# # Moving the low-half split of the first eight weight pieces from VectorE to GpSimd, with the semaphore counts renumbered

A Trainium2 kernel in raw Bass, reviewed for correctness before it was run.

## The reference

~~~python
import math
import jax, jax.numpy as jnp
from jax import lax
import numpy as np
D_MODEL = 2048
BATCH = 1
SEQ = 256
DEPTH = 1
N_META = 16
MIX_WIDTH = D_MODEL
POOL_WIDTH = MIX_WIDTH // 2
CONV_WIDTH = MIX_WIDTH - POOL_WIDTH
POOL_WINDOWS = (2, 4, 8, 16)
N_POOL_GROUPS = len(POOL_WINDOWS)
POOL_GROUP_DIM = POOL_WIDTH // N_POOL_GROUPS
CONV_HEADS = 8
CONV_KSIZE = 31
IN_WIDTH = POOL_WIDTH + 2 * CONV_WIDTH
PEER_HEADS = 8
PEER_NKEYS = 128
PEER_EXPERTS = PEER_NKEYS * PEER_NKEYS
PEER_QDIM = 256
PEER_HALF = PEER_QDIM // 2
PEER_TOPK = 16
PEER_ROWS = 16
RMS_EPS = 1e-6
LN_EPS = 1e-5
kernel_name = "hymba_pool_conformer_peer_block"
def rms_norm(x, g):
    xf = x.astype(jnp.float32)
    y = xf * lax.rsqrt(jnp.mean(xf * xf, axis=-1, keepdims=True) + RMS_EPS)
    return (y * g.astype(jnp.float32)).astype(x.dtype)
def layer_norm(x, g, b):
    xf = x.astype(jnp.float32)
    mu = jnp.mean(xf, axis=-1, keepdims=True)
    xc = xf - mu
    var = jnp.mean(xc * xc, axis=-1, keepdims=True)
    y = xc * lax.rsqrt(var + LN_EPS) * g.astype(jnp.float32) + b.astype(jnp.float32)
    return y.astype(x.dtype)
def causal_multiscale_pool(xp):
    T = xp.shape[1]
    xf = xp.astype(jnp.float32)
    c0 = jnp.concatenate([jnp.zeros_like(xf[:, :1]), jnp.cumsum(xf, axis=1)], axis=1)
    t = jnp.arange(T, dtype=jnp.int32)
    win = jnp.array(POOL_WINDOWS, dtype=jnp.int32)
    lo = jnp.maximum(t[:, None] + 1 - win[None, :], 0)
    g_idx = jnp.arange(N_POOL_GROUPS, dtype=jnp.int32)[None, :]
    window_sum = c0[:, 1:] - c0[:, lo, g_idx]
    count = (t[:, None] + 1 - lo).astype(jnp.float32)
    mean = window_sum / count[None, :, :, None]
    return (mean - xf).astype(xp.dtype)
def causal_depthwise_conv(x, w, b):
    C = x.shape[-1]
    K = w.shape[0]
    y = lax.conv_general_dilated(
        x, w[:, None, :], window_strides=(1,), padding=[(K - 1, 0)],
        dimension_numbers=("NWC", "WIO", "NWC"), feature_group_count=C)
    return y + b
def peer_ffn(xn, wq, keys, down, up):
    B, T, D = xn.shape
    q = (xn @ wq).reshape(B, T, PEER_HEADS, 2, PEER_HALF)
    s = jnp.einsum("bthpd,hpnd->bthpn", q, keys).astype(jnp.float32)
    sv, si = lax.top_k(s, PEER_TOPK)
    cand_score = (sv[..., 0, :, None] + sv[..., 1, None, :]).reshape(B, T, PEER_HEADS, PEER_TOPK * PEER_TOPK)
    cand_idx = (si[..., 0, :, None] * PEER_NKEYS + si[..., 1, None, :]).reshape(B, T, PEER_HEADS, PEER_TOPK * PEER_TOPK)
    top_score, pos = lax.top_k(cand_score, PEER_TOPK)
    expert_idx = jnp.take_along_axis(cand_idx, pos, axis=-1)
    gate = jax.nn.softmax(top_score, axis=-1).astype(xn.dtype)
    R = B * T
    nb = R // PEER_ROWS
    def block(args):
        xb, ib, gb = args
        u = jnp.take(down, ib, axis=0)
        hidden = jnp.einsum("rd,rhkd->rhk", xb, u)
        act = gb * jax.nn.gelu(hidden, approximate=False)
        v = jnp.take(up, ib, axis=0)
        return jnp.einsum("rhk,rhkd->rd", act, v)
    out = lax.map(block, (xn.reshape(nb, PEER_ROWS, D),
                          expert_idx.reshape(nb, PEER_ROWS, PEER_HEADS, PEER_TOPK),
                          gate.reshape(nb, PEER_ROWS, PEER_HEADS, PEER_TOPK)))
    return out.reshape(B, T, D)
def setup_inputs(seed: int = 0) -> dict:
    key = jax.random.key(seed)
    ks = jax.random.split(key, 20)
    f32 = jnp.float32
    D, L = D_MODEL, DEPTH
    def nrm(k, shape, scale):
        return jax.random.normal(k, shape, f32) * scale
    return {
        "x": nrm(ks[0], (BATCH, SEQ, D), 1.0),
        "meta_tokens": nrm(ks[1], (N_META, D), 1.0),
        "mix_norm_g": 1.0 + nrm(ks[2], (L, D), 0.02),
        "w_in": nrm(ks[3], (L, D, IN_WIDTH), D ** -0.5),
        "pool_w": nrm(ks[4], (L, N_POOL_GROUPS, POOL_GROUP_DIM, POOL_GROUP_DIM), POOL_GROUP_DIM ** -0.5),
        "pool_scale": 1.0 + nrm(ks[5], (L, POOL_WIDTH), 0.02),
        "conv_dw_w": nrm(ks[6], (L, CONV_KSIZE, CONV_WIDTH), CONV_KSIZE ** -0.5),
        "conv_dw_b": nrm(ks[7], (L, CONV_WIDTH), 0.02),
        "conv_ln_g": 1.0 + nrm(ks[8], (L, CONV_WIDTH), 0.02),
        "conv_ln_b": nrm(ks[9], (L, CONV_WIDTH), 0.02),
        "conv_pw_w": nrm(ks[10], (L, CONV_WIDTH, CONV_WIDTH), CONV_WIDTH ** -0.5),
        "conv_pw_b": nrm(ks[11], (L, CONV_WIDTH), 0.02),
        "w_out": nrm(ks[12], (L, MIX_WIDTH, D), MIX_WIDTH ** -0.5),
        "ffn_norm_g": 1.0 + nrm(ks[13], (L, D), 0.02),
        "peer_wq": nrm(ks[14], (L, D, PEER_HEADS * PEER_QDIM), D ** -0.5),
        "peer_keys": nrm(ks[15], (L, PEER_HEADS, 2, PEER_NKEYS, PEER_HALF), PEER_HALF ** -0.5),
        "peer_down": nrm(ks[16], (L, PEER_EXPERTS, D), D ** -0.5),
        "peer_up": nrm(ks[17], (L, PEER_EXPERTS, D), 0.5),
        "final_norm_g": 1.0 + nrm(ks[18], (D,), 0.02),
    }
def reference(x, meta_tokens, mix_norm_g, w_in, pool_w, pool_scale, conv_dw_w, conv_dw_b,
              conv_ln_g, conv_ln_b, conv_pw_w, conv_pw_b, w_out, ffn_norm_g, peer_wq,
              peer_keys, peer_down, peer_up, final_norm_g):
    B = x.shape[0]
    meta = jnp.broadcast_to(meta_tokens[None].astype(x.dtype), (B, N_META, D_MODEL))
    h = jnp.concatenate([meta, x], axis=1)
    T = h.shape[1]
    for l in range(DEPTH):
        hn = rms_norm(h, mix_norm_g[l])
        proj = hn @ w_in[l]
        xp = proj[..., :POOL_WIDTH]
        xa = proj[..., POOL_WIDTH:POOL_WIDTH + CONV_WIDTH]
        xg = proj[..., POOL_WIDTH + CONV_WIDTH:]
        pooled = causal_multiscale_pool(xp.reshape(B, T, N_POOL_GROUPS, POOL_GROUP_DIM))
        ya = jnp.einsum("btgc,gcd->btgd", pooled, pool_w[l]).reshape(B, T, POOL_WIDTH) * pool_scale[l]
        glu = xa * jax.nn.sigmoid(xg)
        cv = causal_depthwise_conv(glu, conv_dw_w[l], conv_dw_b[l])
        cv = jax.nn.silu(layer_norm(cv, conv_ln_g[l], conv_ln_b[l]))
        yb = cv @ conv_pw_w[l] + conv_pw_b[l]
        h = h + jnp.concatenate([ya, yb], axis=-1) @ w_out[l]
        h = h + peer_ffn(rms_norm(h, ffn_norm_g[l]), peer_wq[l], peer_keys[l], peer_down[l], peer_up[l])
    h = rms_norm(h, final_norm_g)
    return h[:, N_META:]
_drawn_inputs = setup_inputs
def setup_inputs(seed=0):
    import zlib
    import numpy as np
    out = dict(_drawn_inputs(seed))
    spreads = {}
    factors = {}
    for name, (base, spread) in spreads.items():
        noise = np.random.default_rng([zlib.crc32(name.encode()), seed]).standard_normal(out[name].shape)
        drawn = base * np.exp(spread * noise) if base else spread * noise
        out[name] = __import__('jax').numpy.asarray(drawn.astype(out[name].dtype))
    for name, factor in factors.items():
        out[name] = (out[name] * factor).astype(out[name].dtype)
    return out
~~~

## The kernel before

This version passed the check below.

Parts that the change does not touch are left out, as marked.

~~~python
from contextlib import ExitStack
import concourse.bass as bass
from concourse import mybir
P = 128
F32 = mybir.dt.float32
F32R = mybir.dt.float32r
BF16 = mybir.dt.bfloat16
U32 = mybir.dt.uint32
ALU = mybir.AluOpType
ACT = mybir.ActivationFunctionType
AX = mybir.AxisListType
D = 2048
KD = D // P
META, SEQ = 16, 256
T = META + SEQ
TT = SEQ // P
W = 1024
CT = W // P
TAPS = 31
PAD = TAPS - 1 - META
WINDOWS = (2, 4, 8, 16)
HEADS, TOPK, NKEYS = 8, 16, 128
SLOTS = HEADS * TOPK
RMS_EPS, LN_EPS = 1e-6, 1e-5
LOWEST = -3.4028235e38
CHUNK = 1024
PROJ_TILES = 3 * CT
C_CONV = 4 * CT
C_PROJ = 2 * PROJ_TILES
C_PW = CT
C_POOL = 2
C_OUT = 2 * KD
C_WQ = 2 * KD
FRONT = C_PROJ + C_PW + C_POOL + C_OUT + C_WQ
RAW = 4
PIECE = CHUNK // 2
SPLIT = 8
Q_PW = 2 * (C_PROJ - C_CONV)
Q_POOL = Q_PW + 2 * C_PW
Q_OUT = Q_POOL + 2 * C_POOL
Q_WQ = Q_OUT + 2 * C_OUT
Q_DOWN = Q_WQ + 2 * C_WQ
PIECES_WQ = 2 * C_WQ
UP0 = FRONT + 2 * NKEYS
HALF = NKEYS // 2
TOK = 4
PARTS = 3
PLAIN_TILES = 32
ROUTE_TILE = 24
CONV_OPS = TAPS + 1
RANK_OPS = 32
RANK_READ = (6, 16)
TAIL_OPS = 19
STEPS = SEQ // TOK
WARM = 13
V_MIX, V_PS, V_DW, V_DB, V_LG, V_LB, V_PB, V_FFN = 0, 16, 24, 272, 280, 288, 296, 304
V_COLS = 320
def bass_hymba_peer_block(nc, hT_d, x_d, front_d, down_d, up_d, keys_d, vec_d, fg_d, out_d):
    spill_d = nc.dram_tensor("residual", (P, TT, D), F32, kind="Internal").ap()
    base = nc.sbuf_base + (-nc.sbuf_base) % 64
    top = [base]
    def at(name, shape, dt, offset):
        return nc.alloc_sbuf_tensor_at(name, shape, dt, offset=offset)
    def place(name, shape, dt):
        n = 2 if dt == BF16 else 4
        for s in shape[1:]:
            n *= s
        offset = top[0]
        top[0] += n + (-n) % 32
        return at(name, shape, dt, offset), offset
    gated, o_gated = place("gated", [P, NKEYS, SEQ], F32)
    raw, o_raw = place("raw", [P, RAW, CHUNK], F32)
    wh, _ = place("wh", [P, SPLIT, PIECE], F32R)
    wl, _ = place("wl", [P, SPLIT, PIECE], F32R)
# ... lines 75 to 93 left out
    def early(name, shape, offset, dt=F32):
        return at(name, shape, dt, o_gated + offset)
    hn = early("hn", [P, KD, T], 0)
    glu = early("glu", [P, CT, PAD + T], 17408)
# ... lines 98 to 126 left out
    cand_left = early("cand_left", [P, TT, TOPK * TOPK], 84992)
    topv = early("topv", [P, TT, HEADS, TOPK], 87040)
    pos = early("pos", [P, TT, HEADS, TOPK], 88064, U32)
    pos_u = early("pos_u", [P, 2, TT * SLOTS], 89088, U32)
    pos_f = early("pos_f", [P, 2, TT * SLOTS], 91136)
    route = early("route", [P, 3, TT, SLOTS], 93184)
    norm = early("norm", [P, 2, TT * HEADS], 96256)
    match = early("match", [P, SLOTS, TOPK], 120832)
    res2 = at("res2", [P, TT, D], F32, o_xl)
    fg = at("fg", [P, D], F32, o_xh)
    junk2 = at("junk2", [P, D], F32, o_xh + 8192)
    outb = at("outb", [P, TT, D], F32, o_raw)
    ctx = ExitStack()
    ps = ctx.enter_context(nc.psum_tensor("ps", [P, 8, 512], F32))
    def sem(name):
        return ctx.enter_context(nc.semaphore(name))
    s_hT = [sem(f"hT_loaded{g}") for g in range(4)]
    s_raw = [sem(f"raw_loaded{s}") for s in range(RAW)]
    s_vec, s_x, s_keys, s_fg, s_res2 = sem("vec_loaded"), sem("x_loaded"), sem("keys_loaded"), sem("fg_loaded"), sem("res2_loaded")
    s_spill, s_out = sem("residual_spilled"), sem("out_stored")
    ones_ready, iota_ready, pad_ready, ident_ready = sem("ones_ready"), sem("iota_ready"), sem("pad_ready"), sem("ident_ready")
    front_used, wh_ready, wl_ready, wq_low_ready, piece_used = (
        sem("front_used"), sem("wh_ready"), sem("wl_ready"), sem("wq_low_ready"), sem("piece_used"))
    hnh_ready, hnl_ready = sem("hnh_ready"), sem("hnl_ready")
    act_h_ready, act_l_ready, pooled_h_ready, pooled_l_ready = (
        sem("act_h_ready"), sem("act_l_ready"), sem("pooled_h_ready"), sem("pooled_l_ready"))
    warm, half_ssq, table_ready = sem("warm"), sem("half_ssq"), sem("table_ready")
    sq_ready, sq_added, ssq1, var1, std1, rs1, hn_ready = (
        sem("sq_ready"), sem("sq_added"), sem("ssq1"), sem("var1"), sem("std1"), sem("rs1"), sem("hn_ready"))
    gate_ready, value_ready, sig_ready, glu_ready, tap_done = (
        sem("gate_ready"), sem("value_ready"), sem("sig_ready"), sem("glu_ready"), sem("tap_done"))
    mean_done, xc_ready, cvsq_ready, var_done = sem("mean_done"), sem("xc_ready"), sem("cvsq_ready"), sem("var_done")
    var2, std2, rs2, ln_ready, silu_ready = sem("var2"), sem("std2"), sem("rs2"), sem("ln_ready"), sem("silu_ready")
    xp_ready, pool_step, pooled_ready = sem("xp_ready"), sem("pool_step"), sem("pooled_ready")
    yh_ready, yl_ready, res_ready = sem("yh_ready"), sem("yl_ready"), sem("res_ready")
    ssq3, sum3, var3, std3, rs3, xn_ready = sem("ssq3"), sem("sum3"), sem("var3"), sem("std3"), sem("rs3"), sem("xn_ready")
    xT_ps, xh_ready, xl_ready = sem("xT_ps"), sem("xh_ready"), sem("xl_ready")
    q_ready, score_done, rank = sem("q_ready"), sem("score_done"), sem("rank")
    z_ready, e_ready, tail, route_ps, slot_ready = sem("z_ready"), sem("e_ready"), sem("tail"), sem("route_ps"), sem("slot_ready")
    gelu_ready, tile_ready = sem("gelu_ready"), sem("tile_ready")
    eq_ready, onehot_ready, g_done, g_read = sem("eq_ready"), sem("onehot_ready"), sem("g_done"), sem("g_read")
    ah_ready, al_ready = sem("ah_ready"), sem("al_ready")
    quarter_done, h3_ready, ssq4, sum4 = sem("quarter_done"), sem("h3_ready"), sem("ssq4"), sem("sum4")
    var4, std4, rs4, fin = sem("var4"), sem("std4"), sem("rs4"), sem("fin")
    block = ctx.enter_context(nc.Block())
    def chunk(table, index):
        return table[bass.ds(index, 1)].rearrange("a p f -> (a p) f")
    def loads(c):
        return 16 * (c // RAW + 1)
    def gated_tile(i):
        return gated[:, bass.ds(i, 1), :].rearrange("p a t -> p (a t)")
    def bcast(ap, count):
        return ap.rearrange("p (n o) -> p n o", o=1).broadcast_to((P, ap.shape[1], count))
    def raw_piece(q):
        c = C_CONV + q // 2
        return raw[:, c % RAW, q % 2 * PIECE:(q % 2 + 1) * PIECE]
    def low_piece(q):
        return wl[:, q % SPLIT, :], raw_piece(q), wh[:, q % SPLIT, :].bitcast(F32)
    @block.sync
    def _(sp):
        def load_tokens(g):
            sp.dma_start(hT[:, 4 * g:4 * g + 4, :], hT_d[:, 4 * g:4 * g + 4, :]).then_inc(s_hT[g], 16)
        load_tokens(0)
        sp.dma_start(vec[:], vec_d).then_inc(s_vec, 16)
        for c, groups in enumerate(((1, 2), (3,), (), ())):
            sp.dma_start(raw[:, c, :], chunk(front_d, c)).then_inc(s_raw[c], 16)
            for g in groups:
                load_tokens(g)
        def load_rows(part):
            cols = slice(part * 512, (part + 1) * 512)
            sp.dma_start(res[:, :, cols], x_d[:, :, cols]).then_inc(s_x, 16)
        load_rows(0)
        for part in range(4):
            lo = 1 + 2 * part
            with sp.Fori(lo, lo + 2) as it:
                for u in range(RAW):
                    sp.wait_ge(front_used, it * RAW + (u + 1 - RAW))
                    sp.dma_start(raw[:, u, :], chunk(front_d, it * RAW + u)).then_inc(s_raw[u], 16)
            if part < 3:
                load_rows(part + 1)
        def after_split(c, it=0):
            q = 2 * (c - RAW - C_CONV) + 2
            sp.wait_ge(wl_ready, it * (2 * RAW) + (q if q <= Q_WQ else q - PIECES_WQ))
        first = C_CONV + RAW
        with sp.Fori(0, (FRONT - C_WQ - first) // RAW) as it:
            for u in range(RAW):
                after_split(first + u, it)
                sp.dma_start(raw[:, u, :], chunk(front_d, it * RAW + (first + u))).then_inc(s_raw[u], 16)
        sp.wait_ge(piece_used, Q_OUT)
        sp.dma_start(keys[:], keys_d).then_inc(s_keys, 16)
        for c in range(first + (FRONT - C_WQ - first) // RAW * RAW, FRONT - C_WQ + RAW):
            after_split(c)
            sp.dma_start(raw[:, c % RAW, :], chunk(front_d, c)).then_inc(s_raw[c % RAW], 16)
        with sp.Fori(1, C_WQ // RAW) as it:
            for u in range(RAW):
                c = FRONT - C_WQ + u
                sp.wait_ge(wq_low_ready, it * (2 * RAW) + (2 * (u - RAW) + 2))
                sp.dma_start(raw[:, c % RAW, :], chunk(front_d, it * RAW + c)).then_inc(s_raw[c % RAW], 16)
        for u in range(RAW):
            sp.wait_ge(wq_low_ready, PIECES_WQ + 2 * (u - RAW) + 2)
            sp.dma_start(raw[:, (FRONT + u) % RAW, :], chunk(down_d, u)).then_inc(s_raw[(FRONT + u) % RAW], 16)
        for table, begin, skip in ((down_d, FRONT, 1), (up_d, UP0, 0)):
            with sp.Fori(skip, 2 * NKEYS // RAW) as it:
                for u in range(RAW):
                    after_split(begin + u + (RAW if skip else 0), it - 1 if skip else it)
                    slot = (begin + u) % RAW
                    sp.dma_start(raw[:, slot, :], chunk(table, it * RAW + u)).then_inc(s_raw[slot], 16)
        for t in range(TT):
            for w in range(4):
                sp.wait_ge(fin, 4 * t + w + 1)
                cols = slice(w * 512, (w + 1) * 512)
                sp.dma_start(out_d[t][:, cols], outb[:, t, cols]).then_inc(s_out, 16)
        sp.wait_ge(s_out, 16 * 4 * TT)
    @block.gpsimd
    def _(pool):
        nc.gpsimd.memset(ones[:], 1.0).then_inc(ones_ready, 1)
        nc.gpsimd.memset(glu[:, :, 0:PAD], 0.0).then_inc(pad_ready, 1)
        nc.gpsimd.iota(iota[:], [[1, P]], base=0, channel_multiplier=0,
                       allow_small_or_imprecise_dtypes=True).then_inc(iota_ready, 1)
        nc.gpsimd.iota(small[:, 0:1], [[0, 1]], base=0, channel_multiplier=1,
                       allow_small_or_imprecise_dtypes=True).then_inc(iota_ready, 1)
        for n, (a, b) in enumerate(((0, 4), (8, 12), (0, 8))):
            pool.wait_ge(*((sq_ready, 2 * n + 2) if n < 2 else (sq_added, 2)))
            nc.gpsimd.tensor_tensor(squares[:, a:a + 4, :], squares[:, a:a + 4, :], squares[:, b:b + 4, :],
                                    ALU.add).then_inc(sq_added, 1)
        for k in range(KD):
            pool.wait_ge(hnh_ready, k + 1)
            nc.gpsimd.tensor_tensor(hnl[:, k, :], hn[:, k, :], hnh[:, k, :].bitcast(F32), ALU.subtract).then_inc(hnl_ready, 1)
        step = 0
        for g, window in enumerate(WINDOWS):
            tiles = slice(2 * g, 2 * g + 2)
            pool.wait_ge(xp_ready, 2 * g + 2)
            if g == 0:
                pool.wait_ge(rs1, 1)
                pool.wait_ge(ssq1, 1)
            nc.gpsimd.tensor_tensor(xp[:, tiles, :], xp[:, tiles, :],
                                    rstd1[:].rearrange("p (a t) -> p a t", a=1).broadcast_to((P, 2, T)),
                                    ALU.mult).then_inc(pool_step, 1)
            step += 1
            pool.wait_ge(pool_step, step)
            src, span = xp, 1
            while span < window:
                dst = sum_b if src is sum_a else sum_a
                lo = 2 * span - 1
                nc.gpsimd.tensor_tensor(dst[:, tiles, lo:T], src[:, tiles, lo:T], src[:, tiles, lo - span:T - span],
                                        ALU.add).then_inc(pool_step, 1)
                step += 1
                pool.wait_ge(pool_step, step)
                src, span = dst, 2 * span
            dst = sum_b if src is sum_a else sum_a
            nc.gpsimd.tensor_scalar(dst[:, tiles, META:T], src[:, tiles, META:T], 1.0 / window, None,
                                    ALU.mult).then_inc(pool_step, 1)
            step += 1
            pool.wait_ge(pool_step, step)
            nc.gpsimd.tensor_tensor(pooled[:, tiles, :], dst[:, tiles, META:T], xp[:, tiles, META:T],
                                    ALU.subtract).then_inc(pooled_ready, 1)
        with pool.Fori(0, 2 * HEADS // 2) as it:
            for u in range(2):
                for part in range(4):
                    q = Q_WQ + 4 * u + part
                    pool.wait_ge(wh_ready, it * 8 + (q + 1))
                    nc.gpsimd.tensor_tensor(*low_piece(q), ALU.subtract).then_inc(wq_low_ready, 1)
    @block.scalar
    def _(act):
        for g in range(4):
            act.wait_ge(s_hT[g], 16)
            nc.scalar.activation(squares[:, 4 * g:4 * g + 4, :], hT[:, 4 * g:4 * g + 4, :], ACT.Square).then_inc(sq_ready, 1)
        for k in range(KD):
            act.wait_ge(hn_ready, k + 1)
            nc.scalar.activation(hnh[:, k, :], hn[:, k, :], ACT.Copy).then_inc(hnh_ready, 1)
        act.wait_ge(var1, 1)
        nc.scalar.activation(rstd1[:], rstd1[:], ACT.Sqrt).then_inc(std1, 1)
        def glu_gate(c, u):
            act.wait_ge(gate_ready, c + 1)
            nc.scalar.activation(sig[:, u, :], sig[:, u, :], ACT.Sigmoid).then_inc(sig_ready, 1)
        def high(q, count, it=0):
            for n in range(q, q + count):
                c = C_CONV + n // 2
                if n % 2 == 0:
                    act.wait_ge(s_raw[c % RAW], it * 16 + loads(c))
                if n >= SPLIT:
                    act.wait_ge(piece_used, it * 8 + (n - SPLIT + 1))
                nc.scalar.activation(wh[:, n % SPLIT, :], raw_piece(n), ACT.Copy).then_inc(wh_ready, 1)
        for u in range(2):
            glu_gate(u, u)
# ... lines 312 to 317 left out
        def keep_xp(n):
            act.wait_ge(piece_used, 4 * (n + 1))
            nc.scalar.activation(xp[:, n, :], ps[:, n % 4, 0:T], ACT.Copy).then_inc(xp_ready, 1)
        for n in range(2):
# ... lines 322 to 343 left out
        for m in range(CT):
            act.wait_ge(piece_used, Q_PW + 2 * m + 2)
            nc.scalar.activation(xh[:, CT + m, :], ps[:, m % 4, 0:SEQ], ACT.Identity,
                                 bias=vec[:, V_PB + m:V_PB + m + 1]).then_inc(yh_ready, 1)
# ... lines 348 to 353 left out
        for m in range(CT):
            act.wait_ge(piece_used, Q_POOL + m // 2 + 1)
            nc.scalar.activation(xh[:, m, :], ps[:, m % 4, 0:SEQ], ACT.Copy,
                                 scale=vec[:, V_PS + m:V_PS + m + 1]).then_inc(yh_ready, 1)
# ... lines 358 to 364 left out
        with act.Fori(5, 2 * C_OUT // 8) as it:
            high(Q_OUT, 8, it)
        high(Q_WQ, 6)
        act.wait_ge(half_ssq, TT)
        nc.scalar.activation(small[:, 1:2], small[:, 0:1], ACT.Sqrt).then_inc(table_ready, 1)
# ... lines 370 to 376 left out
        nc.scalar.activation(small[:, 2:4], small[:, 2:4], ACT.Sqrt).then_inc(std3, 1)
        high(Q_WQ + 6, 2)
        act.dma_start(spill_d, res[:]).then_inc(s_spill, 16)
        for k in range(KD):
# ... lines 381 to 383 left out
        def query(n, u):
            act.wait_ge(piece_used, n * 4 + (Q_WQ + 4))
            nc.scalar.activation(qT[:, u, :], ps[:, u, 0:SEQ], ACT.Copy).then_inc(q_ready, 1)
        for u in range(2):
# ... lines 388 to 394 left out
        def gelu_into(out, i, u):
            act.wait_ge(piece_used, i * 4 + (Q_DOWN + 4))
            nc.scalar.activation(out, ps[:, u, 0:SEQ], ACT.Gelu).then_inc(gelu_ready, 1)
        act.wait_ge(s_spill, 16)
        def direct_tiles(lo, hi):
            with act.Fori(lo // 2, hi // 2) as it:
                for u in range(2):
                    gelu_into(gated_tile(it * 2 + u), it * 2 + u, u)
                    high(Q_DOWN + 8 + 4 * u, 4, it)
        for u in range(2):
            gelu_into(gated_tile(u), u, u)
            high(Q_DOWN + 8 + 4 * u, 4)
        act.wait_ge(z_ready, 1)
        nc.scalar.activation(route[:, 2], route[:, 2], ACT.Exp).then_inc(e_ready, 1)
# ... lines 409 to 414 left out
        for i in (HALF, HALF + 1):
            gelu_into(gelu[:, i % 2, :], i, i % 2)
            high(Q_DOWN + 8 + 4 * (i % 2), 4, HALF // 2)
        def high_gated(i, u):
            nc.scalar.activation(ah[:, u, :], gated_tile(i), ACT.Copy).then_inc(ah_ready, 1)
        with act.Fori(HALF // 2 + 1, NKEYS // 2 - 1) as it:
            for u in range(2):
                act.wait_ge(tile_ready, it * 2 + (u - HALF - 1))
                gelu_into(gelu[:, u, :], it * 2 + u, u)
                high(Q_DOWN + 8 + 4 * u, 4, it)
        for u in range(2):
            i = NKEYS - 2 + u
            act.wait_ge(tile_ready, i - HALF - 1)
            gelu_into(gelu[:, u, :], i, u)
            high(Q_DOWN + 4 * i + 8, 4)
            if u == 0:
                for n in range(2):
                    high_gated(HALF + n, n)
        act.wait_ge(tile_ready, NKEYS - HALF)
        act.wait_ge(g_read, 2 * STEPS)
        q_up = Q_DOWN + 4 * NKEYS
        for lo, hi, shift in ((0, HALF // 2 - 1, HALF), (HALF // 2 - 1, NKEYS // 2 - 1, -HALF)):
            with act.Fori(lo, hi) as it:
# ... lines 438 to 455 left out
    def _(pe):
# ... lines 457 to 460 left out
        m.then_inc(warm, 1)
        def proj_tile(it, u, first=False):
            for half in range(2):
                c = 2 * u + half
                pe.wait_ge(s_raw[c % RAW], it * 32 + loads(c))
                for k in range(8):
                    kk = 8 * half + k
                    if first:
                        pe.wait_ge(hn_ready, kk + 1)
                    m = matmul(ps[:, u, 0:T], raw[:, c % RAW, k * P:(k + 1) * P], hn[:, kk, :],
                               start=(kk == 0), stop=(kk == KD - 1))
                m.then_inc(front_used, 1)
        for u in range(4):
            proj_tile(0, u, first=(u == 0))
            if u == 1:
                pe.wait_ge(sq_added, 3)
                for k in range(4):
                    m = matmul(ps[:, 4, 0:T], ones[:], squares[:, k, :], start=(k == 0), stop=(k == 3))
                m.then_inc(ssq1, 1)
        with pe.Fori(1, 2 * CT // 4) as it:
            for u in range(4):
                if u % 2 == 0:
                    pe.wait_ge(glu_ready, it * 2 + (u // 2 - 1))
                proj_tile(it, u)
        def split_products(out, weights, high_x, low_x, start, stop, swap=False):
            slot, cols = weights
            w_h, w_l = wh[:, slot, cols], wl[:, slot, cols]
            for a, b, begin, end in ((w_h, high_x, start, False), (w_h, low_x, False, False), (w_l, high_x, False, stop)):
                m = matmul(out, b, a, start=begin, stop=end) if swap else matmul(out, a, b, start=begin, stop=end)
            return m
        def piece_ready(q, it=0):
            if Q_WQ <= q < Q_DOWN:
                pe.wait_ge(wq_low_ready, it * 8 + (q - Q_WQ + 1))
            else:
                pe.wait_ge(wl_ready, it * 8 + (q + 1 - (PIECES_WQ if q >= Q_DOWN else 0)))
        def block_cols(k):
            return slice(k * P, (k + 1) * P)
        def pool_tile(n):
            if n < 4:
                pe.wait_ge(glu_ready, CT - 1 + n // 2)
            else:
                pe.wait_ge(xp_ready, n - 3)
            for part in range(4):
                q = 4 * n + part
                piece_ready(q)
                for k in range(4):
                    kk = 4 * part + k
                    if n == 0:
                        pe.wait_ge(hnl_ready, kk + 1)
                    m = split_products(ps[:, n % 4, 0:T], (q % SPLIT, block_cols(k)), hnh[:, kk, :], hnl[:, kk, :],
                                       kk == 0, kk == KD - 1)
                m.then_inc(piece_used, 1)
        for n in range(3):
            pool_tile(n)
        for k in range(CT):
            pe.wait_ge(tap_done, CONV_OPS * (k + 1))
# ... lines 517 to 526 left out
        for m in range(CT):
            if m < 4:
                pe.wait_ge(xp_ready, 5 + m)
            else:
                pe.wait_ge(yl_ready, m - 3)
            for part in range(2):
                q = Q_PW + 2 * m + part
                piece_ready(q)
                for k in range(4):
# ... lines 536 to 538 left out
                    last = split_products(ps[:, m % 4, 0:SEQ], (q % SPLIT, block_cols(k)), act_h[:, kk, :],
                                          act_l[:, kk, :], kk == 0, kk == CT - 1)
                last.then_inc(piece_used, 1)
        for g in range(len(WINDOWS)):
            q = Q_POOL + g
            piece_ready(q)
            pe.wait_ge(pooled_l_ready, g + 1)
            for d in range(2):
                m = 2 * g + d
                pe.wait_ge(yl_ready, CT + m - 3)
                for k in range(2):
                    last = split_products(ps[:, m % 4, 0:SEQ], (q % SPLIT, block_cols(2 * d + k)),
                                          pooled_h[:, 2 * g + k, :], pooled_l[:, 2 * g + k, :], k == 0, k == 1)
            last.then_inc(piece_used, 1)
        for half in range(2):
            for n in range(KD):
                k = (n + CT) % KD
                pe.wait_ge(yl_ready, n + 1 if half == 0 else KD)
                for w in range(2):
                    q = Q_OUT + 2 * (half * KD + n) + w
                    piece_ready(q)
                    for t in range(TT):
                        tok = slice(t * P, (t + 1) * P)
                        last = split_products(ps[:, 4 * (1 - half) + 2 * t + w, :], (q % SPLIT, slice(0, PIECE)),
                                              xh[:, k, tok], xl[:, k, tok], n == 0, n == KD - 1, swap=True)
                    last.then_inc(piece_used, 1)
        def query(it, v, first=False):
            if not first:
                pe.wait_ge(q_ready, it * 4 + (v - 1))
            for part in range(4):
                q = Q_WQ + 4 * v + part
                piece_ready(q, it * 2)
                for k in range(4):
                    kk = 4 * part + k
                    m = split_products(ps[:, v % 2, 0:SEQ], (q % SPLIT, block_cols(k)), xh[:, kk, :], xl[:, kk, :],
                                       kk == 0, kk == KD - 1)
                m.then_inc(piece_used, 1)
        def scores(it, v, first=False):
            head, half = v // 2, v % 2
            pe.wait_ge(q_ready, it * 4 + (v + 1))
            if not first:
                pe.wait_ge(rank, it * (2 * RANK_OPS) + ((head - 2) * RANK_OPS + RANK_READ[half]))
            for t in range(TT):
# ... lines 582 to 585 left out
        for k in range(KD + 6):
# ... lines 587 to 594 left out
            if kk >= 0:
# ... lines 596 to 600 left out
                if kk % 4 == 3:
                    last.then_inc(piece_used, 1)
        pe.wait_ge(s_keys, 16)
        for v in range(1, 4):
            query(0, v, first=(v == 1))
            scores(0, v - 1, first=True)
        def queries(it, first=False):
            query(it, 0)
            scores(it - 1, 3, first=first)
# ... lines 610 to 615 left out
        scores(HEADS // 2 - 1, 3)
        def down_tile(it, u, first=False, steps=()):
            if not first:
                pe.wait_ge(gelu_ready, it * 2 + (u - 1))
            for part in range(4):
                q = Q_DOWN + 4 * u + part
                piece_ready(q, it)
                for k in range(4):
                    kk = 4 * part + k
                    m = split_products(ps[:, u, 0:SEQ], (q % SPLIT, block_cols(k)), xh[:, kk, :], xl[:, kk, :],
                                       kk == 0, kk == KD - 1)
                m.then_inc(piece_used, 1)
                if part % 2 and part // 2 < len(steps):
                    gate_step(*steps[part // 2])
        def gate_step(s, slot, first=False):
            if not first:
                pe.wait_ge(g_read, s - 1)
# ... lines 633 to 656 left out
        with pe.Fori(HALF // 2, NKEYS // 2) as it:
            for u in range(2):
                down_tile(it, u, steps=[(it * 2 + u, u)])
        q_up = Q_DOWN + 4 * NKEYS
        def up_part(t, u, part, start=False, stop=False):
            tok = slice(t * P, (t + 1) * P)
            return split_products(ps[:, 4 * t + part, :], ((q_up + 4 * u + part) % SPLIT, slice(0, PIECE)), ah[:, u, tok],
                                  al[u][:, tok], start, stop, swap=True)
        def up_tile(it, u, start=False):
            pe.wait_ge(al_ready, it * 2 + (u + 1))
            for part in range(4):
                piece_ready(q_up + 4 * u + part, it)
                if start:
                    pe.wait_ge(*((gelu_ready, NKEYS - 1 + part) if part < 2 else (g_read, 2 * STEPS)))
                for t in range(TT):
                    m = up_part(t, u, part, start)
                m.then_inc(piece_used, 1)
        up_tile(0, 0, start=True)
        up_tile(0, 1)
# ... lines 676 to 678 left out
        for t in range(TT):
            for u in range(2):
                pe.wait_ge(al_ready, NKEYS - 1 + u)
                for part in range(4):
                    piece_ready(Q_DOWN + 4 * (2 * NKEYS - 2 + u) + part)
                    m = up_part(t, u, part, stop=(u == 1))
                    if u == 1:
                        m.then_inc(quarter_done, 1)
    @block.vector
    def _(dve):
# ... lines 689 to 702 left out
        def low(q, count=4, it=0):
            for n in range(q, q + count):
                dve.wait_ge(wh_ready, it * 8 + (n + 1))
                v_.tensor_tensor(*low_piece(n), ALU.subtract).then_inc(wl_ready, 1)
        def conv_tile(c, u, pieces=()):
            dve.wait_ge(front_used, c * 4 + 4)
            v_.tensor_tensor(sig[:, u, :], ps[:, 2 * u + 1, 0:T], rstd1[:], ALU.mult).then_inc(gate_ready, 1)
            value = glu[:, bass.ds(c, 1), PAD:PAD + T].rearrange("p a t -> p (a t)")
# ... lines 711 to 716 left out
            for j in range(TAPS):
                x = glu[:, bass.ds(c, 1), j:j + SEQ].rearrange("p a t -> p (a t)")
                w = vec[:, bass.ds(c * TAPS + (V_DW + j), 1)]
                if j in pieces:
                    low(*pieces[j])
                if j >= 2:
                    dve.wait_ge(tap_done, c * CONV_OPS + (j - 1))
                if j == 0:
                    ins = v_.tensor_scalar(acc, x, w, vec[:, bass.ds(c + V_DB, 1)], ALU.mult, ALU.add)
                elif j == 1:
                    ins = v_.tensor_scalar(odd[:], x, w, None, ALU.mult)
                else:
                    dst = odd[:] if j % 2 else acc
                    ins = v_.scalar_tensor_tensor(out=dst, in0=x, scalar=w, in1=dst, op0=ALU.mult, op1=ALU.add)
                ins.then_inc(tap_done, 1)
            dve.wait_ge(tap_done, c * CONV_OPS + TAPS)
            v_.tensor_tensor(acc, acc, odd[:], ALU.add).then_inc(tap_done, 1)
            dve.wait_ge(tap_done, c * CONV_OPS + CONV_OPS)
        dve.wait_ge(pad_ready, 1)
        with dve.Fori(0, CT // 2 - 1) as it:
            for u in range(2):
                conv_tile(it * 2 + u, u)
        conv_tile(CT - 2, 0, pieces={20: (0, 2), 27: (2, 2), 30: (4, 2)})
        conv_tile(CT - 1, 1, pieces={4: (6, 2), 12: (8, 4)})
        low(12, 4)
        dve.wait_ge(mean_done, 1)
        mean = ps[:, 5:6, 0:SEQ].broadcast_to((P, CT, SEQ))
        v_.scalar_tensor_tensor(out=cv[:], in0=mean, scalar=-1.0 / W, in1=cv[:], op0=ALU.mult, op1=ALU.add).then_inc(xc_ready, 1)
        low(16, 8)
        dve.wait_ge(var_done, 1)
        v_.tensor_scalar(rstd2[:], ps[:, 6, 0:SEQ], 1.0 / W, LN_EPS, ALU.mult, ALU.add).then_inc(var2, 1)
        low(24, 4)
        dve.wait_ge(std2, 1)
        v_.reciprocal(rstd2[:], rstd2[:]).then_inc(rs2, 1)
        dve.wait_ge(rs2, 1)
        v_.tensor_tensor(cv[:], cv[:], rstd2[:].rearrange("p (a t) -> p a t", a=1).broadcast_to((P, CT, SEQ)),
                         ALU.mult).then_inc(ln_ready, 1)
        low(28, 4)
        for k in range(CT):
            dve.wait_ge(act_h_ready, k + 1)
            v_.tensor_tensor(act_l[:, k, :], act_cv[:, k, :], act_h[:, k, :].bitcast(F32), ALU.subtract).then_inc(act_l_ready, 1)
        low(Q_PW, 8)
        for m in range(CT):
            dve.wait_ge(yh_ready, m + 1)
            v_.scalar_tensor_tensor(out=xl[:, CT + m, :], in0=ps[:, m % 4, 0:SEQ], scalar=vec[:, V_PB + m:V_PB + m + 1],
                                    in1=xh[:, CT + m, :].bitcast(F32), op0=ALU.add, op1=ALU.subtract).then_inc(yl_ready, 1)
            low(Q_PW + 8 + 2 * m, 2)
            if m % 2:
                g = m // 2
                dve.wait_ge(pooled_h_ready, g + 1)
                v_.tensor_tensor(pooled_l[:, 2 * g:2 * g + 2, :], pooled[:, 2 * g:2 * g + 2, :],
                                 pooled_h[:, 2 * g:2 * g + 2, :].bitcast(F32), ALU.subtract).then_inc(pooled_l_ready, 1)
        for m in range(CT):
            dve.wait_ge(yh_ready, CT + m + 1)
            v_.scalar_tensor_tensor(out=xl[:, m, :], in0=ps[:, m % 4, 0:SEQ], scalar=vec[:, V_PS + m:V_PS + m + 1],
                                    in1=xh[:, m, :].bitcast(F32), op0=ALU.mult, op1=ALU.subtract).then_inc(yl_ready, 1)
        low(Q_OUT + 4, 4)
        with dve.Fori(1, 5) as it:
            low(Q_OUT, 8, it)
        dve.wait_ge(s_x, 16 * 4)
        def join(half, w, t):
            part = res[:, t, half * 1024 + w * 512:half * 1024 + w * 512 + 512]
            v_.tensor_tensor(part, part, ps[:, 4 * (1 - half) + 2 * t + w, :], ALU.add).then_inc(res_ready, 1)
        dve.wait_ge(piece_used, Q_OUT + 2 * KD)
        for t in range(TT):
            for w in range(2):
# ... lines 783 to 785 left out
        for w in range(2):
            dve.wait_ge(piece_used, Q_WQ - 1 + w)
            for t in range(TT):
                join(1, w, t)
# ... lines 790 to 801 left out
        for k in range(KD):
            dve.wait_ge(xh_ready, k + 1)
            v_.scalar_tensor_tensor(out=xl[:, k, :], in0=ps[:, 2 + k % 6, 0:SEQ], scalar=vec[:, V_FFN + k:V_FFN + k + 1],
                                    in1=xh[:, k, :].bitcast(F32), op0=ALU.mult, op1=ALU.subtract).then_inc(xl_ready, 1)
        done = [0]
        def ranked(ins):
# ... lines 808 to 822 left out
        for h in range(HEADS):
            for half in range(2):
                if h == HEADS - 1:
                    low(Q_DOWN + 4 * half, 4)
                dve.wait_ge(score_done, 2 * h + half + 1)
                top16(lambda t: sv[:, t, h, half, :], lambda t: si_u[:, t, h, half, :],
                      lambda t: ps[:, 2 + h % 2 * 2 + half, t * P:(t + 1) * P], lambda t: left[:, t, :])
            for t in range(TT):
                first = bcast(sv[:, t, h, 0, :], TOPK)
                second = sv[:, t, h, 1:2, :].broadcast_to((P, TOPK, TOPK))
                ranked(v_.tensor_tensor(cand[:, t, :].rearrange("p (a b) -> p a b", a=TOPK), first, second, ALU.add))
# ... lines 834 to 848 left out
        down_low(1, 1)
        v_.tensor_tensor(exp_, top, top[:, :, 0:1].broadcast_to((P, TT * HEADS, TOPK)), ALU.subtract).then_inc(z_ready, 1)
        tailed(v_.tensor_copy(si[:].rearrange("p t h c k -> p (t h c k)"), si_u[:].rearrange("p t h c k -> p (t h c k)")))
        tailed(v_.tensor_scalar(pos_u[:, 0, :], pos[:].rearrange(flat), 4, None, ALU.logical_shift_right))
# ... lines 853 to 880 left out
        def plain(lo, hi):
            with dve.Fori(lo // 2, hi // 2) as it:
                for u in range(2):
                    down_low(it, u)
        def onehots(s, u, half, first=False):
            if not first:
                dve.wait_ge(g_done, s - 1)
# ... lines 888 to 909 left out
        dve.wait_ge(slot_ready, 3)
        v_.tensor_tensor(gate_left[:], ps[:, 6, 0:SEQ], slot_gate[:, 0, :], ALU.subtract).then_inc(tail, 1)
        dve.wait_ge(tail, TAIL_OPS + 1)
        v_.tensor_copy(slot_gate[:, 1, :], gate_left[:]).then_inc(tail, 1)
        dve.wait_ge(tail, TAIL_OPS + 2)
        v_.tensor_tensor(slot_gate[:, 2, :], gate_left[:], slot_gate[:, 1, :], ALU.subtract).then_inc(tail, 1)
        dve.wait_ge(tail, TAIL_OPS + 3)
        for i in (PLAIN_TILES, PLAIN_TILES + 1):
# ... lines 918 to 937 left out
        def low_gated(i, n, u):
            dve.wait_ge(ah_ready, n + 1)
            v_.tensor_tensor(al[u][:], gated_tile(i), ah[:, u, :].bitcast(F32), ALU.subtract).then_inc(al_ready, 1)
        def one_step_tile(it, u):
            down_low(it, u)
# ... lines 943 to 993 left out
def kernel(**inputs):
# ... lines 995 to 1030 left out
    aps = [nc.dram_tensor(k, v.shape, mybir.dt.from_np(v.dtype), kind="ExternalInput").ap() for k, v in arrays.items()]
    out = nc.dram_tensor("out", (TT, P, D), F32, kind="ExternalOutput").ap()
# ... lines 1033 to 1036 left out
~~~

## The change

The kernel splits each 512-column weight piece into a rounded high half (`wh`, made on ScalarE) and a residual low half (`wl`). For the first eight pieces the residual was computed on VectorE between convolution taps. This version has GpSimd compute those eight, since it is free after the `hnl` subtractions, so the VectorE convolution runs with fewer interruptions and the first pool-projection tiles can start sooner. The GpSimd semaphore becomes `pool_low_ready`, counting eight early pieces and then the 64 query pieces, and `lows(q)` converts a piece number into the shortened VectorE count in `wl_ready`.

~~~diff
--- before.py
+++ after.py
@@ -40,8 +40,9 @@
 Q_OUT = Q_POOL + 2 * C_POOL
 Q_WQ = Q_OUT + 2 * C_OUT
 Q_DOWN = Q_WQ + 2 * C_WQ
 PIECES_WQ = 2 * C_WQ
+FIRST = 8
 UP0 = FRONT + 2 * NKEYS
 HALF = NKEYS // 2
 TOK = 4
 PARTS = 3
@@ -144,10 +145,10 @@
     s_raw = [sem(f"raw_loaded{s}") for s in range(RAW)]
     s_vec, s_x, s_keys, s_fg, s_res2 = sem("vec_loaded"), sem("x_loaded"), sem("keys_loaded"), sem("fg_loaded"), sem("res2_loaded")
     s_spill, s_out = sem("residual_spilled"), sem("out_stored")
     ones_ready, iota_ready, pad_ready, ident_ready = sem("ones_ready"), sem("iota_ready"), sem("pad_ready"), sem("ident_ready")
-    front_used, wh_ready, wl_ready, wq_low_ready, piece_used = (
-        sem("front_used"), sem("wh_ready"), sem("wl_ready"), sem("wq_low_ready"), sem("piece_used"))
+    front_used, wh_ready, wl_ready, pool_low_ready, piece_used = (
+        sem("front_used"), sem("wh_ready"), sem("wl_ready"), sem("pool_low_ready"), sem("piece_used"))
     hnh_ready, hnl_ready = sem("hnh_ready"), sem("hnl_ready")
     act_h_ready, act_l_ready, pooled_h_ready, pooled_l_ready = (
         sem("act_h_ready"), sem("act_l_ready"), sem("pooled_h_ready"), sem("pooled_l_ready"))
     warm, half_ssq, table_ready = sem("warm"), sem("half_ssq"), sem("table_ready")
@@ -179,8 +180,10 @@
         return ap.rearrange("p (n o) -> p n o", o=1).broadcast_to((P, ap.shape[1], count))
     def raw_piece(q):
         c = C_CONV + q // 2
         return raw[:, c % RAW, q % 2 * PIECE:(q % 2 + 1) * PIECE]
+    def lows(q):
+        return q - FIRST - (0 if q <= Q_WQ else PIECES_WQ)
     def low_piece(q):
         return wl[:, q % SPLIT, :], raw_piece(q), wh[:, q % SPLIT, :].bitcast(F32)
     @block.sync
     def _(sp):
@@ -204,11 +207,13 @@
                     sp.dma_start(raw[:, u, :], chunk(front_d, it * RAW + u)).then_inc(s_raw[u], 16)
             if part < 3:
                 load_rows(part + 1)
         def after_split(c, it=0):
-            q = 2 * (c - RAW - C_CONV) + 2
-            sp.wait_ge(wl_ready, it * (2 * RAW) + (q if q <= Q_WQ else q - PIECES_WQ))
-        first = C_CONV + RAW
+            sp.wait_ge(wl_ready, it * (2 * RAW) + lows(2 * (c - RAW - C_CONV) + 2))
+        for u in range(RAW):
+            sp.wait_ge(pool_low_ready, 2 * u + 2)
+            sp.dma_start(raw[:, u, :], chunk(front_d, C_CONV + RAW + u)).then_inc(s_raw[u], 16)
+        first = C_CONV + 2 * RAW
         with sp.Fori(0, (FRONT - C_WQ - first) // RAW) as it:
             for u in range(RAW):
                 after_split(first + u, it)
                 sp.dma_start(raw[:, u, :], chunk(front_d, it * RAW + (first + u))).then_inc(s_raw[u], 16)
@@ -219,12 +224,12 @@
             sp.dma_start(raw[:, c % RAW, :], chunk(front_d, c)).then_inc(s_raw[c % RAW], 16)
         with sp.Fori(1, C_WQ // RAW) as it:
             for u in range(RAW):
                 c = FRONT - C_WQ + u
-                sp.wait_ge(wq_low_ready, it * (2 * RAW) + (2 * (u - RAW) + 2))
+                sp.wait_ge(pool_low_ready, it * (2 * RAW) + (FIRST + 2 * (u - RAW) + 2))
                 sp.dma_start(raw[:, c % RAW, :], chunk(front_d, it * RAW + c)).then_inc(s_raw[c % RAW], 16)
         for u in range(RAW):
-            sp.wait_ge(wq_low_ready, PIECES_WQ + 2 * (u - RAW) + 2)
+            sp.wait_ge(pool_low_ready, FIRST + PIECES_WQ + 2 * (u - RAW) + 2)
             sp.dma_start(raw[:, (FRONT + u) % RAW, :], chunk(down_d, u)).then_inc(s_raw[(FRONT + u) % RAW], 16)
         for table, begin, skip in ((down_d, FRONT, 1), (up_d, UP0, 0)):
             with sp.Fori(skip, 2 * NKEYS // RAW) as it:
                 for u in range(RAW):
@@ -251,8 +256,11 @@
                                     ALU.add).then_inc(sq_added, 1)
         for k in range(KD):
             pool.wait_ge(hnh_ready, k + 1)
             nc.gpsimd.tensor_tensor(hnl[:, k, :], hn[:, k, :], hnh[:, k, :].bitcast(F32), ALU.subtract).then_inc(hnl_ready, 1)
+        for q in range(FIRST):
+            pool.wait_ge(wh_ready, q + 1)
+            nc.gpsimd.tensor_tensor(*low_piece(q), ALU.subtract).then_inc(pool_low_ready, 1)
         step = 0
         for g, window in enumerate(WINDOWS):
             tiles = slice(2 * g, 2 * g + 2)
             pool.wait_ge(xp_ready, 2 * g + 2)
@@ -284,9 +292,9 @@
             for u in range(2):
                 for part in range(4):
                     q = Q_WQ + 4 * u + part
                     pool.wait_ge(wh_ready, it * 8 + (q + 1))
-                    nc.gpsimd.tensor_tensor(*low_piece(q), ALU.subtract).then_inc(wq_low_ready, 1)
+                    nc.gpsimd.tensor_tensor(*low_piece(q), ALU.subtract).then_inc(pool_low_ready, 1)
     @block.scalar
     def _(act):
         for g in range(4):
             act.wait_ge(s_hT[g], 16)
@@ -488,12 +496,14 @@
             for a, b, begin, end in ((w_h, high_x, start, False), (w_h, low_x, False, False), (w_l, high_x, False, stop)):
                 m = matmul(out, b, a, start=begin, stop=end) if swap else matmul(out, a, b, start=begin, stop=end)
             return m
         def piece_ready(q, it=0):
-            if Q_WQ <= q < Q_DOWN:
-                pe.wait_ge(wq_low_ready, it * 8 + (q - Q_WQ + 1))
+            if q < FIRST:
+                pe.wait_ge(pool_low_ready, q + 1)
+            elif Q_WQ <= q < Q_DOWN:
+                pe.wait_ge(pool_low_ready, it * 8 + (FIRST + q - Q_WQ + 1))
             else:
-                pe.wait_ge(wl_ready, it * 8 + (q + 1 - (PIECES_WQ if q >= Q_DOWN else 0)))
+                pe.wait_ge(wl_ready, it * 8 + lows(q + 1))
         def block_cols(k):
             return slice(k * P, (k + 1) * P)
         def pool_tile(n):
             if n < 4:
@@ -735,10 +745,10 @@
         dve.wait_ge(pad_ready, 1)
         with dve.Fori(0, CT // 2 - 1) as it:
             for u in range(2):
                 conv_tile(it * 2 + u, u)
-        conv_tile(CT - 2, 0, pieces={20: (0, 2), 27: (2, 2), 30: (4, 2)})
-        conv_tile(CT - 1, 1, pieces={4: (6, 2), 12: (8, 4)})
+        conv_tile(CT - 2, 0)
+        conv_tile(CT - 1, 1, pieces={22: (8, 4)})
         low(12, 4)
         dve.wait_ge(mean_done, 1)
         mean = ps[:, 5:6, 0:SEQ].broadcast_to((P, CT, SEQ))
         v_.scalar_tensor_tensor(out=cv[:], in0=mean, scalar=-1.0 / W, in1=cv[:], op0=ALU.mult, op1=ALU.add).then_inc(xc_ready, 1)
~~~

## The check

The check is the build for the chip, then a run in the instruction-level simulator with its race detector on. The run must end, and the outputs must be finite and agree with the reference within bounds. The ways it can end:

A. it passes
B. a data race: two accesses to the same memory (SBUF, PSUM or DRAM) that nothing orders, a PSUM bank conflict among them
C. a semaphore race: a wait that different increments can meet, or an increment or clear that is not ordered with a wait and can change what the wait sees
D. deadlock or hang: instructions wait on each other for ever, whether the build finds the cycle, the simulator stops, or the run times out
E. NaN or inf turns up in an output or on the way
F. wrong values: finite, but they differ from the reference by more than the check allows
G. a read of memory that was never written or still holds another tile's data, or an access out of bounds
H. the build refuses the kernel: no space, an operand or instruction that the hardware rules do not allow, or a check of the builder such as low-precision accumulation
I. the chip stops the program with an error

## The review, before the run

**Constants.** `C_CONV` = 32, `FRONT` = 122, `Q_PW` = 32, `Q_OUT` = 52, `Q_WQ` = 116, `Q_DOWN` = 180, `UP0` = 378. Pieces 0–7 are chunks 32–35, raw slots 0–3.

**wl_ready.**
- VectorE now increments it for pieces 8–115 (108 times), then from 180 on.
- `lows(116)` = 108 and `lows(181)` = 181 − 8 − 64 = 109, so the count is continuous across the query gap.
- `piece_ready(8)` waits for 1.
- No call passes a `q` in 117–179 to `lows`.

**pool_low_ready.**
- GpSimd is the only producer and works in order: counts 1–8 early, 9–72 for the query pieces.
- `FIRST + q - Q_WQ + 1` gives 9 at q = 116.
- `q < FIRST` occurs only in `pool_tile(0)` and `pool_tile(1)`, with `it` = 0.

**Raw slots and SP.**
- Chunk 36+u waits `2 * u + 2`, both pieces of chunk 32+u. Slot u is right because 36 % 4 = 0.
- `first` becomes 40. The loop makes 50 // 4 = 12 trips (chunks 40–87), and the tail still starts at 88. Chunk 40 waits `lows(10)` = 2.
- Chunk 93 waits `lows(116)` = 108, which is reached.
- The query reload at `it` = 1, u = 0 waits 8 + 8 − 8 + 2 = 10, meaning pieces 116 and 117.
- The first `down_d` chunk waits 66, which is query piece 58 and so chunk 118, the slot's last holder.
- The fifth `down_d` chunk waits `lows(182)` = 110, pieces 180 and 181.
- Each slot still receives every chunk once, in order, so `loads(c)` holds. A reload cannot overlap the earlier load on its semaphore, because the residual waits `wh_ready` and ScalarE waited `s_raw`.

**wh and wl reuse.**
- VectorE writes piece 8 into the `wl` slot GpSimd wrote for piece 0.
- The order is: VectorE waits `wh_ready` 9, ScalarE waits `piece_used` 1, PE waits `pool_low_ready` 1.
- The same chain protects GpSimd's read of `wh` from ScalarE's overwrite. The old handover from query to down pieces used this pattern.
- The placement offsets of `wh` and `wl` are thrown away (`_`), which argues against overlays that earlier writes could hit.

**Deadlock.**
- GpSimd's new waits need `wh_ready` 1–8. ScalarE needs only `s_raw` for these, with no `piece_used`.
- Chunk 35 needs `front_used` 32, and PE reaches that after `glu_ready` 6.
- The old VectorE order took pieces 0–5 inside `conv_tile(CT - 2)`. The unchanged ScalarE stream must therefore produce them before the last gate.
- At tap 22 of the last tile VectorE waits `wh_ready` 12, hence `piece_used` 4. That comes from `pool_tile(0)`, which needs `glu_ready` 7, `hnl_ready` 16 and `pool_low_ready` 4. None of these waits on VectorE past tile 6's GLU.
- GpSimd reaches its windows after the eight pieces, and nothing before that point needs a window result.

**PSUM.** Tiles 0 and 1 may now run earlier against VectorE. They write banks 0 and 1, last read for convolution tile 6 and covered by `pe.wait_ge(glu_ready, CT - 1 + n // 2)` = 7. Tile 2 writes bank 2 and waits for 8. Banks 2 and 3, which VectorE may still be reading, are separate. The Trainium skill's page on PSUM says collisions are per bank and quadrant, so this is clean.

**Operands and numerics.** The GpSimd instruction is the same `low_piece` subtract already used for query pieces. It touches only SBUF, and the Trainium skill's GPSIMD reference rules out only PSUM. The arithmetic per element is unchanged.

**Least trust.** `xp_ready` 2 used to imply, through `wl_ready` 8, that VectorE had reached tap 4 of the last tile. It now implies `gate_ready` 8 but only `glu_ready` 7. An overlay of `xp`, `sum_a`, `sum_b` or `pooled` on `sig` in the hidden layout would lose its order. `odd`, `glu` and `cv` live beyond that point in either version, so only `sig` could matter, and sharing it looks unlikely. A hidden absolute wait on `wl_ready` or a leftover `wq_low_ready` is the other possibility. Every visible use was converted.

A 0.91, B 0.03, C 0.01, D 0.02, E 0.003, F 0.01, G 0.005, H 0.01, I 0.002.

Forecast: A.

## The result

The version passed the check.

## Which parts matter

Each of these was run through the same check:

- the change without its part at lines 208 to 210 (from `q = 2 * (c - RAW - C_CONV) + 2`) of the kernel before: deadlocked ("DeadlockException: Deadlock detected! / simulate(): machine quiescent with 52 timeline(s) still parked — deadlock: /   core 0 I-2062: parked on DeviceAcquire { device: Engine { engine: PE, component: WAIT_STAGE }, role: OTHER, parts: DeviceParts { mask: 65535, mode: 0 } }")

## Why

The change moves the first eight counts from `wl_ready` to the GpSimd counter, and it holds because every printed waiter names the counter that now counts its pieces. `wl_ready` counts VectorE's pieces 8 to 115 (108 increments), then 180 onward. `pool_low_ready` counts GpSimd's pieces 0 to 7 as 1 to 8, then the 64 query pieces as 9 to 72.

**The peeled loads on SP are needed.** Chunks 36 to 39 overwrite the raw slots of chunks 32 to 35, which hold pieces 0 to 7. GpSimd is now the last reader of those, so the new loop waits `sp.wait_ge(pool_low_ready, 2 * u + 2)`. GpSimd subtracts only after `wh_ready`, so ScalarE's read of the same chunk is over too.

The run without lines 208 to 210 deadlocked. There `first` is 36 again, and the first `after_split` waits for `wl_ready` 2. In code order:

- SP stands at that wait, ahead of the `dma_start` of chunk 36.
- VectorE's first increment of `wl_ready` is now piece 8, at tap 22 of the last convolution tile. It stands behind a wait for `wh_ready` 9.
- ScalarE's copy of piece 8 stands behind `act.wait_ge(s_raw[c % RAW], it * 16 + loads(c))` with c = 36, which is `s_raw[0]` at 160, the tenth load of slot 0. That is chunk 36.

So SP waits for VectorE, VectorE for ScalarE, and ScalarE for SP's next load. PE can finish tiles 0 and 1 and then waits for `wl_ready` 1 at piece 8. The message shows an instruction parked on acquiring PE's wait stage but names no semaphore; the cycle is read from the code.

**The later counts.** Chunk 40 waits `lows(10)` = 2, pieces 8 and 9. Chunk 93 waits `lows(116)` = 108, through piece 115. The first query reload waits for `pool_low_ready` 10, the first `down_d` chunk for 66, and the fifth, the first to go back to `wl_ready`, for `lows(182)` = 110, pieces 180 and 181. Each names the last piece of the slot's previous chunk.

The boundary test `q <= Q_WQ` matters: with `<`, `lows(116)` would be 44. Chunk 93 could then be loaded over pieces not yet split, and PE could read piece 115 early (not run). Leaving `FIRST` out of the query waits would make them pass eight pieces too soon (not run).

**Two writers of `wl`.** VectorE writes piece 8 where GpSimd wrote piece 0. VectorE waits for `wh_ready` 9; ScalarE makes that piece only after `piece_used` 1; PE signals that after reading piece 0, for which it waited on `pool_low_ready` 1. If `piece_ready` had no branch for `q < FIRST`, it would compute `lows(q + 1)` at or below zero, a count that stands for no finished piece, so that wait would not protect PE's read (not run).

**No new cycle through GpSimd.** Its eight subtractions come after the `hnl` loop and before the pooling windows. They need only `wh_ready` 1 to 8, and ScalarE needs no `piece_used` for those. Tile 0 needs `hnl_ready` and `pool_low_ready`, neither of which depends on a window.

**PSUM banks.** Tiles 0 and 1 no longer wait for subtractions placed among VectorE's taps, but `pe.wait_ge(glu_ready, CT - 1 + n // 2)` still holds them.

The full version passed with the race detector on, which also covers the layout left out above. Only one part was removed in a run, so the other conversions rest on the counts and the pass. Nothing shown settles whether the version is faster.

## On a chip

The pass does not show a gain in time on a chip: the Trainium skill's SBUF page says a VectorE instruction with two SBUF inputs contends with a GpSimd instruction that reads SBUF, and the second to issue blocks until the first ends. The accumulating taps, as the code has them, can meet the eight moved subtractions in that way. No chip run is shown, so timing and values there are open.

## The review in hindsight

The forecast of a pass was right. The step that decided it was counting both semaphores as sequences of piece numbers and then checking the SP reloads around each handover against the last piece of the slot's previous chunk: "Chunk 36+u waits `2 * u + 2`, both pieces of chunk 32+u" and "Chunk 40 waits `lows(10)` = 2". The run with that part left out confirms that the change needs it.

The review checked that these loads wait for the right count but did not say what the old wait would have done: `wl_ready` cannot move before piece 8, and piece 8 lies in chunk 36. Its deadlock section follows GpSimd's, ScalarE's, PE's and VectorE's waits and does not mention that loop through SP, which the reviewed version does not contain.

Its least trusted place was an overlay on `sig` in lines left out above. The pass found no race there, and the review had called such sharing unlikely.

## What to carry to other kernels

When work moves from one engine to another and its semaphore is split, list for each counter which items it now counts, and convert every waiter, including the DMA queue that refills the buffer. A refill left on the old counter can deadlock, as the run here shows: the counter's first increment may need the very data the refill would bring. Check the first wait after each handover between counters, and the last one before it, with real numbers.
